# A change to a kernel

A Trainium2 kernel in Tile. Each change is traced through the code before it is run; then its result is given, and at the end why.

## The reference

~~~python
import jax, jax.numpy as jnp
from jax import lax
import numpy as np
D_MODEL = 1024
BATCH = 1
SEQ = 2048
DEPTH = 1
N_META = 16
BLOCK = 128
PAD = BLOCK - N_META
HEAD_DIM = 64
SB_HEADS = 8
SB_WIDTH = SB_HEADS * HEAD_DIM
SWA_Q_HEADS = 16
SWA_KV_HEADS = 2
SWA_GROUP = SWA_Q_HEADS // SWA_KV_HEADS
SWA_WIDTH = SWA_Q_HEADS * HEAD_DIM
SWA_KV_WIDTH = SWA_KV_HEADS * HEAD_DIM
WINDOW = 128
ROPE_THETA = 10000.0
RMS_EPS = 1e-6
SPLITS = (SB_WIDTH, SB_WIDTH, SB_WIDTH, SWA_WIDTH, SWA_KV_WIDTH, SWA_KV_WIDTH, SB_WIDTH, SWA_WIDTH, D_MODEL, D_MODEL)
IN_COLS = sum(SPLITS)
kernel_name = "hybrid_stickbreak_swa_sink_gated"
def rms_norm(x, g):
    xf = x.astype(jnp.float32)
    y = xf * lax.rsqrt(jnp.mean(xf * xf, axis=-1, keepdims=True) + RMS_EPS)
    return (y * g.astype(jnp.float32)).astype(x.dtype)
def rope(x, pos):
    half = HEAD_DIM // 2
    inv = ROPE_THETA ** (-jnp.arange(half, dtype=jnp.float32) / half)
    ang = pos.astype(jnp.float32)[:, None] * inv[None, :]
    cos = jnp.cos(ang)[None, :, None, :]
    sin = jnp.sin(ang)[None, :, None, :]
    x1 = x[..., :half].astype(jnp.float32)
    x2 = x[..., half:].astype(jnp.float32)
    out = jnp.concatenate([x1 * cos - x2 * sin, x2 * cos + x1 * sin], axis=-1)
    return out.astype(x.dtype)
def stick_breaking_attention(q, k, v, valid):
    B, L, H, d = q.shape
    scale = d ** -0.5
    outs = []
    for blk in range(L // BLOCK):
        q0 = blk * BLOCK
        end = q0 + BLOCK
        z = jnp.einsum('bqhd,bkhd->bhqk', q[:, q0:end], k[:, :end],
                       preferred_element_type=jnp.float32) * scale
        t = q0 + jnp.arange(BLOCK)
        s = jnp.arange(end)
        mask = (s[None, :] < t[:, None]) & valid[None, :end]
        log_beta = jax.nn.log_sigmoid(z)
        log_1m = jnp.where(mask, log_beta - z, 0.0)
        rev = lax.cumsum(log_1m, axis=3, reverse=True)
        suffix = jnp.concatenate([rev[..., 1:], jnp.zeros_like(rev[..., :1])], axis=-1)
        w = jnp.where(mask, jnp.exp(log_beta + suffix), 0.0)
        outs.append(jnp.einsum('bhqk,bkhd->bqhd', w.astype(v.dtype), v[:, :end]))
    return jnp.concatenate(outs, axis=1)
def sliding_window_sink_attention(q, k, v, sinks, valid):
    B, L, Hq, d = q.shape
    nb = L // BLOCK
    scale = d ** -0.5
    qb = q.reshape(B, nb, BLOCK, SWA_KV_HEADS, SWA_GROUP, d)
    def band(t):
        tb = t.reshape(B, nb, BLOCK, SWA_KV_HEADS, d)
        prev = jnp.pad(tb[:, :-1], ((0, 0), (1, 0), (0, 0), (0, 0), (0, 0)))
        return jnp.concatenate([prev, tb], axis=2)
    kb, vb = band(k), band(v)
    vblk = valid.reshape(nb, BLOCK)
    kvalid = jnp.concatenate([jnp.pad(vblk[:-1], ((1, 0), (0, 0)), constant_values=False), vblk], axis=1)
    scores = jnp.einsum('bnqhgd,bnkhd->bnhgqk', qb, kb,
                        preferred_element_type=jnp.float32) * scale
    diff = (BLOCK + jnp.arange(BLOCK))[:, None] - jnp.arange(2 * BLOCK)[None, :]
    mask = ((diff >= 0) & (diff < WINDOW))[None] & kvalid[:, None, :]
    scores = jnp.where(mask[None, :, None, None], scores, -jnp.inf)
    sink = sinks.astype(jnp.float32).reshape(SWA_KV_HEADS, SWA_GROUP)[None, None, :, :, None, None]
    sink = jnp.broadcast_to(sink, scores.shape[:-1] + (1,))
    probs = jax.nn.softmax(jnp.concatenate([scores, sink], axis=-1), axis=-1)[..., :-1]
    o = jnp.einsum('bnhgqk,bnkhd->bnqhgd', probs.astype(v.dtype), vb)
    return o.reshape(B, L, Hq * d)
def setup_inputs(seed: int = 0) -> dict:
    key = jax.random.key(seed)
    ks = jax.random.split(key, 10)
    f32 = jnp.float32
    x = jax.random.normal(ks[0], (BATCH, SEQ, D_MODEL), f32)
    meta_tokens = jax.random.normal(ks[1], (N_META, D_MODEL), f32)
    norm_gain = 1.0 + 0.02 * jax.random.normal(ks[2], (DEPTH, D_MODEL), f32)
    w_in = jax.random.normal(ks[3], (DEPTH, D_MODEL, IN_COLS), f32) * D_MODEL ** -0.5
    w_branch_sb = jax.random.normal(ks[4], (DEPTH, SB_WIDTH, D_MODEL), f32) * SB_WIDTH ** -0.5
    w_branch_swa = jax.random.normal(ks[5], (DEPTH, SWA_WIDTH, D_MODEL), f32) * SWA_WIDTH ** -0.5
    w_out = jax.random.normal(ks[6], (DEPTH, D_MODEL, D_MODEL), f32) * D_MODEL ** -0.5
    attn_sinks = jax.random.normal(ks[7], (DEPTH, SWA_Q_HEADS), f32)
    final_norm_gain = 1.0 + 0.02 * jax.random.normal(ks[8], (D_MODEL,), f32)
    return {"x": x, "meta_tokens": meta_tokens, "norm_gain": norm_gain, "w_in": w_in,
            "w_branch_sb": w_branch_sb, "w_branch_swa": w_branch_swa, "w_out": w_out,
            "attn_sinks": attn_sinks, "final_norm_gain": final_norm_gain}
def reference(x, meta_tokens, norm_gain, w_in, w_branch_sb, w_branch_swa, w_out, attn_sinks, final_norm_gain):
    B = x.shape[0]
    meta = jnp.broadcast_to(meta_tokens[None].astype(x.dtype), (B, N_META, D_MODEL))
    pad = jnp.zeros((B, PAD, D_MODEL), x.dtype)
    h = jnp.concatenate([pad, meta, x], axis=1)
    L = h.shape[1]
    idx = jnp.arange(L)
    valid = idx >= PAD
    pos = idx - PAD
    offsets = [int(o) for o in np.cumsum(SPLITS)[:-1]]
    for l in range(DEPTH):
        xn = rms_norm(h, norm_gain[l])
        proj = xn @ w_in[l]
        sb_q, sb_k, sb_v, sw_q, sw_k, sw_v, sb_z, sw_z, g_sb, g_sw = jnp.split(proj, offsets, axis=-1)
        o_sb = stick_breaking_attention(sb_q.reshape(B, L, SB_HEADS, HEAD_DIM),
                                        sb_k.reshape(B, L, SB_HEADS, HEAD_DIM),
                                        sb_v.reshape(B, L, SB_HEADS, HEAD_DIM), valid).reshape(B, L, SB_WIDTH)
        q = rope(sw_q.reshape(B, L, SWA_Q_HEADS, HEAD_DIM), pos)
        k = rope(sw_k.reshape(B, L, SWA_KV_HEADS, HEAD_DIM), pos)
        o_sw = sliding_window_sink_attention(q, k, sw_v.reshape(B, L, SWA_KV_HEADS, HEAD_DIM),
                                             attn_sinks[l], valid)
        y_sb = (o_sb * jax.nn.silu(sb_z)) @ w_branch_sb[l]
        y_sw = (o_sw * jax.nn.silu(sw_z)) @ w_branch_swa[l]
        merged = jax.nn.sigmoid(g_sb) * y_sb + jax.nn.sigmoid(g_sw) * y_sw
        h = h + merged @ w_out[l]
    return rms_norm(h, final_norm_gain)[:, BLOCK:]
_drawn_inputs = setup_inputs
def setup_inputs(seed=0):
    import zlib
    import numpy as np
    out = dict(_drawn_inputs(seed))
    spreads = {}
    factors = {'meta_tokens': 4.942, 'norm_gain': 8.0, 'attn_sinks': 8.0, 'final_norm_gain': 3.0}
    for name, (base, spread) in spreads.items():
        noise = np.random.default_rng([zlib.crc32(name.encode()), seed]).standard_normal(out[name].shape)
        drawn = base * np.exp(spread * noise) if base else spread * noise
        out[name] = __import__('jax').numpy.asarray(drawn.astype(out[name].dtype))
    for name, factor in factors.items():
        out[name] = (out[name] * factor).astype(out[name].dtype)
    return out
~~~

## The kernel

This version passes the check below. Parts that the changes do not touch are left out, as marked.

~~~python
from contextlib import ExitStack
import concourse.bass as bass
import concourse.tile as tile
from concourse import mybir
from concourse._compat import with_exitstack
F32 = mybir.dt.float32
F32R = mybir.dt.float32r
I32 = mybir.dt.int32
AF = mybir.ActivationFunctionType
ALU = mybir.AluOpType
AX = mybir.AxisListType
PSUM = bass.MemoryType.PSUM
DRAM = bass.MemoryType.DRAM
P = 128
D = 1024
KT = D // P
SEQ = 2048
NM = 16
GT = 512
# ... lines 20 to 22 left out
LT = (6, 5)
XS = 4
# ... lines 25 to 29 left out
ULAG = 3
AB = 6
QW = 6.0
SB = 4
# ... lines 34 to 39 stand in the diff
    return ap.bitcast(F32)
@with_exitstack
def tile_kernel(ctx, tc, x, xt, meta, metat, gain, w_in, w_sb, w_sw, w_out, sinks, fgain,
                cost, sint, ident_c, sel_c, out):
    nc = tc.nc
    V, A, G, T = nc.vector, nc.scalar, nc.gpsimd, nc.tensor
    def DMA(dst, src):
        return nc.sync.dma_start(*(t.bitcast(F32) if t.dtype == F32R else t for t in (dst, src)))
    ctx.enter_context(tc.manual_schedule(engines={mybir.EngineType.PE}))
    cp = ctx.enter_context(tc.tile_pool(name="const", bufs=1, side="left"))
    dp = ctx.enter_context(tc.tile_pool(name="dram", bufs=1, space=DRAM))
# ... lines 51 to 60 left out
    cp.tile([P, 88], F32, name="pad")
# ... lines 62 to 89 left out
    vsplit, hsplit = [False], [True]
# ... lines 91 to 101 left out
    def evac_split(h, l, acc, scale=1.0):
        A.activation(h, acc, AF.Copy, scale=scale)
        V.scalar_tensor_tensor(l, acc, scale, f32(h), op0=ALU.mult, op1=ALU.subtract)
    def rsqrt(r, ssq, pool, mid=lambda: None, t=None):
        V.tensor_scalar(ssq, ssq, 1.0 / D, EPS, op0=ALU.mult, op1=ALU.add)
        A.activation(r, ssq, AF.Ln)
        A.activation(r, r, AF.Exp, scale=-0.5)
        mid()
        if t is None:
            t = pool.tile([P, 4], F32, tag="nwt", name="nwt", bufs=2)[:r.shape[0], :r.shape[1]]
        V.tensor_tensor(t, r, r, op=ALU.mult)
        V.tensor_tensor(t, t, ssq, op=ALU.mult)
        V.tensor_scalar(t, t, -0.5, 1.5, op0=ALU.mult, op1=ALU.add)
        V.tensor_tensor(r, r, t, op=ALU.mult)
    clock = [0.0]
    def weave(main, side, ratio, credit=0.0):
        for c in main:
            clock[0] += c
            credit = min(credit + c * ratio, 6.0)
            while credit > 0:
                n = next(side, None)
# ... lines 123 to 127 left out
                    break
                credit -= n
        return credit
# ... lines 131 to 136 stand in the diff
    wp = ctx.enter_context(tc.tile_pool(name="w", bufs=1, side="right"))
    kept = {}
    put_off, ready = [], {}
    def load(c0, w=w_in):
        raw = wp.tile([P, KT, P], F32, tag="raw", name="raw", bufs=2)[:, :w.shape[2], :]
        DMA(raw, w[c0 // P])
        return raw
    def weights(c0, w=w_in, raw=None, split=split, keep=True):
        if c0 in ready:
            return ready.pop(c0)
# ... lines 147 to 178 left out
        V.tensor_tensor(a, a, b, op=ALU.mult)
        h, l = ring(), ring()
        A.copy(h, a)
        V.tensor_tensor(l, a, f32(h), op=ALU.subtract)
# ... lines 183 to 188 left out
        V.tensor_tensor(t, h, l, op=ALU.mult)
        h, l = h.bitcast(F32R), l.bitcast(F32R)
        A.copy(h, t)
        V.tensor_tensor(l, t, f32(h), op=ALU.subtract)
# ... lines 193 to 195 left out
        V.tensor_tensor(l, t, f32(h), op=ALU.subtract)
# ... lines 197 to 206 left out
        for name, kk, g in (("b11", k, ga), ("b21", k + HK, ga), ("t1", k, gb), ("b22", k + HK, gb)):
# ... lines 208 to 210 left out
        b11, b21, b12, b22 = (stg() for _ in names)
# ... lines 212 to 217 left out
        t3 = free()
        V.tensor_tensor(t3, b22, b12, op=ALU.subtract)
        V.tensor_tensor(b12, b12, b11, op=ALU.subtract)
        part_split(*blk["t1", k], b12)
        part_split(*blk["b22", k], b22)
        V.tensor_tensor(b22, b22, b12, op=ALU.subtract)
        V.tensor_tensor(b21, b21, b22, op=ALU.subtract)
# ... lines 225 to 243 left out
        one, two = raws
# ... lines 245 to 247 left out
        V.tensor_tensor(r, low[0], low[1], op=ALU.add)
        V.tensor_tensor(q, r, one[0], op=ALU.subtract)
        yield
        w = fill(r, q)
        V.tensor_tensor(q, one[1], q, op=ALU.subtract)
        V.tensor_tensor(r, one[0], low[0], op=ALU.subtract)
# ... lines 254 to 257 left out
        V.tensor_tensor(r, low2[0], low2[1], op=ALU.add)
        V.tensor_tensor(q, r, two[0], op=ALU.subtract)
        yield
        w = fill(r, low[1])
        V.tensor_tensor(r, two[1], q, op=ALU.subtract)
        yield w
        w = fill(q, r)
        V.tensor_tensor(q, two[0], low2[0], op=ALU.subtract)
# ... lines 266 to 268 left out
        ga, gb = groups
        n, m = iter(range(14)), iter(range(14))
        def product(acc, w, name, start=False, stop=False):
# ... lines 272 to 285 left out
        def close(d, z, w):
            gt = gate_of(d, ga)
            product(z, w, "t4", stop=True)
            t = part[d, ga] = new(d, ga)
            V.tensor_tensor(t, z, gt, op=ALU.mult)
# ... lines 291 to 295 left out
        rest = lambda: None
# ... lines 297 to 356 left out
    def finish(ringl, blk, away, blocks, ahead):
        cp = cst.enter_context(tc.tile_pool(name="wb", bufs=1, side="right"))
        banks = iter(range(1 << 30))
# ... lines 360 to 444 left out
                    u = wp.tile([P, KT, P], F32, tag=tag, name="other", bufs=3).rearrange("p k c -> p (k c)")
# ... lines 446 to 507 left out
        hand = ExitStack()
        for half, groups in enumerate(halves):
# ... lines 510 to 532 left out
            def gate_of(d, g):
                more_gates(3)
                key, gt = loaded_gates.pop(0)
                assert key == (d, g), (key, d, g)
                return gt
            def fetch_away(keys, ring):
                with tc.issue_after(loaded[0]) if half else ExitStack():
                    for key in keys:
                        blk[key] = ring(), ring()
                        DMA(f32(blk[key][1]), away[key])
# ... lines 543 to 558 left out
            def before(n):
# ... lines 560 to 562 left out
                if n == 0:
                    more_gates(2)
                    if half == 0:
                        fetch_away(sorted(away)[:1], ringr)
                    got["low2"] = load_low(3)
# ... lines 568 to 576 stand in the diff
                    gen[0].send((got["low2"], next_sum))
                if n == 2:
                    ahead.append(next(gen[0]))
                if n == 3:
                    ahead.append(next(gen[0]))
                    got["low"] = load_low(5)
                if n == 4:
                    ahead.append(next(gen[0]))
                    got["two"] = quarters(load(6 * P, w_sw))
                    second[0] = weight_blocks((got["one"], got["two"]), got["low"], next_sum)
# ... lines 587 to 594 left out
                if n == 8:
                    ahead.append(next(second[0]))
                    next(second[0])
                    second[0].send((got["low2"], next_sum))
                if n in (9, 10, 11):
                    ahead.append(next(second[0]))
                for f in after:
                    f()
                del after[:]
            first_of, after = [], []
            second = [None]
# ... lines 606 to 612 stand in the diff
                    if half:
                        keys = [(t, k) for t in ("t3", "t4") for k in range(HK)]
                    a, b = ((0, 3, 5, 7), (0, 2, 4, 8))[half][n - 1:n + 1]
                    late_splits(*keys[a:b])
                elif n in (4, 5, 6, 7 + half):
                    other_branch((4, 5, 6, 7 + half).index(n), groups[0], ringr)
                elif n in (9, 11, 12, 13):
                    other_branch((9, 11, 12, 13).index(n), groups[1], ringl)
            in_r = {(d, ga) for d in ((0, 2, 3, 4, 6), (0, 2, 3))[half]} | {(2, gb)}
            new = lambda d, g: (ringr if (d, g) in in_r else ringl)(F32)
            if half == 0:
                hand.enter_context(tc.manual_schedule(engines={mybir.EngineType.Activation, mybir.EngineType.DVE}))
            rest = [branch_by_pairs(groups, blk, ahead, part, bank, new, gate_of, before, during, half == 1)]
# ... lines 626 to 631 left out
            for d, g in [(d, g) for ds in ([0, 1], *([d] for d in range(2, 8))) for g in groups for d in ds]:
# ... lines 633 to 638 left out
                rest = []
                gt = small("gt", 3)
# ... lines 641 to 655 left out
            for g in groups:
                for t0 in range(0, 4, 2):
                    res, ssq, scaled_by = {}, {}, {}
                    pair = cp.tile([P, 2, 2], F32, tag="ssq", name="ssq2", bufs=4)
                    def normed(*ts, g=g, t0=t0, pair=pair, res=res):
# ... lines 661 to 663 left out
                        rs = cp.tile([P, 2], F32, tag="rs", name="rs2", bufs=4)[:, :len(ts)]
# ... lines 665 to 675 left out
                    for ch, t in order if paired else sorted(order, key=lambda o: o[1]):
# ... lines 677 to 681 left out
                        ts = slice(t * P, (t + 1) * P)
                        last = end and t == 3
                        if ch == 0:
                            ssq[t] = pair[:, t - t0]
                        sum_of = ssq[t][:, ch:ch + 1]
                        if last:
                            rf = scaled_by[ch] = small("a", AB)
                        for i, c in enumerate((slice(0, GT // 2), slice(GT // 2, GT)) if last and ch else (slice(0, GT),)):
                            acc = bank()[:, :c.stop - c.start]
                            for k in range(KT):
                                (mh, ml), (wh, wl) = merged[k, g], wo[k, ch]
                                T.matmul(acc, lhsT=mh[:, ts], rhs=wh[:, c], start=k == 0, stop=False)
                                T.matmul(acc, lhsT=mh[:, ts], rhs=wl[:, c], start=False, stop=False)
                                T.matmul(acc, lhsT=ml[:, ts], rhs=wh[:, c], start=False, stop=k == KT - 1)
                            r = res[t][:, cs][:, c]
                            V.tensor_tensor(r, acc, r, op=ALU.add)
                            if last:
                                V.tensor_tensor(rf[:, c], r, fg[:, cs][:, c], op=ALU.mult)
                            if i:
# ... lines 701 to 708 stand in the diff
                        if (end or final) and ch and t == t0:
                            normed(t)
                        if not ch or t == t0 or final or not paired:
                            next(side, None)
                        if ch and not paired:
                            normed(t)
                        if last:
                            if ch == 0:
                                s0 = cp.tile([P, 1], F32, tag="rs", name="rs2", bufs=4)
                                V.tensor_scalar(s0, ssq[t][:, 0:1], 1.0 / D, EPS, op0=ALU.mult, op1=ALU.add)
# ... lines 719 to 725 left out
                    for t in (t0, t0 + 1):
                        row = g * GT + t * P
                        if end and t == 3:
                            s1 = sum_of
                            rs, u = (cp.tile([P, 1], F32, tag="rs", name="rs2", bufs=4) for _ in range(2))
# ... lines 731 to 743 left out
    tp = fst.enter_context(tc.tile_pool(name="tmp", bufs=1, side="right"))
    xh, xl = {}, {}
    for tag, shape, n in (("ssq", [P, 2, 4], 3), ("rs", [P, 4], 2), ("rs8", [P, 8], 1), ("nwt", [P, 4], 2)):
        for _ in range(n):
            tp.tile(shape, F32, tag=tag, name=tag, bufs=n)
    def tmp(dt=F32, rows=P):
        return tp.tile([rows, GT], dt, tag="tmp", name="tmp", bufs=9)
    def ring_x(dt=F32):
        return tp.tile([P, GT], dt, tag="xs", name="xs", bufs=XS)
    def sums():
        return tp.tile([P, 2, 4], F32, tag="ssq", name="ssq", bufs=3)
# ... lines 755 to 762 left out
    def scales(ssq, rows, n, tag="rs", mid=lambda: None):
        V.tensor_tensor(ssq[:rows, 0, :n], ssq[:rows, 0, :n], ssq[:rows, 1, :n], op=ALU.add)
        rs = tp.tile([P, 4], F32, tag=tag, name="rs", bufs=2)
# ... lines 766 to 768 left out
        acc = ps("t")
# ... lines 770 to 772 left out
    def scale_rows(rs, rb=None):
        if rb is None:
            rb = tp.tile([P, GT], F32, tag="rb", name="rb", bufs=1)
        A.copy(rb, spread(rs, P, 4))
        return rb
    def x_tiles(key, n):
        xh[key] = xp.tile([P, KT, GT], F32R, tag=f"xh{n}", name="xh")
        xl[key] = xp.tile([P, KT, GT], F32R, tag=f"xl{n}", name="xl")
    def normal(g, k, t, rb):
        V.scalar_tensor_tensor(t, t, gn[:, k:k + 1], rb, op0=ALU.mult, op1=ALU.mult)
# ... lines 783 to 791 stand in the diff
            drain(normal(g, k, t, rb))
    def prep_meta(rs):
        t = ring_x()[:, :KT * NM].rearrange("p (k t) -> p k t", k=KT)
        DMA(t, metat.rearrange("(k p) t -> p k t", p=P))
        rows = spread(rs, NM, 1)
        V.tensor_tensor(t, t, gn.unsqueeze(2).to_broadcast([P, KT, NM]), op=ALU.mult)
        V.tensor_tensor(t, t, rows.unsqueeze(1).to_broadcast([P, KT, NM]), op=ALU.mult)
# ... lines 799 to 801 left out
    def gemm(acc, w, g, more=False, low_last=False):
# ... lines 803 to 821 left out
    def meta_cols(ms, bank="o"):
# ... lines 823 to 825 left out
    def col_tile(w, g, use, first=False, bank="g", mbank="o"):
        acc = ps(bank)
        pm = None
        yield from gemm(acc, w, g, first)
        if first:
            pm = ps(mbank)
            gemm_meta(pm, w)
        use(g, acc, None if pm is None else meta_sum(pm))
        yield 0.65
# ... lines 835 to 873 left out
        V.tensor_tensor(lv, mv, f32(hv), op=ALU.subtract)
# ... lines 875 to 884 left out
    def sb_v(p):
        def use(g, acc, ms):
# ... lines 887 to 894 left out
            def rows():
# ... lines 896 to 898 left out
                hl = tr.rearrange("p (b a d) -> p a b d", b=4, a=2)
# ... lines 900 to 906 left out
            def meta():
# ... lines 908 to 925 left out
            if g % 2 == 0:
                for a, t in enumerate(vfirst):
                    r = slice(64 * a, 64 * a + 64)
                    G.tensor_copy(t[r, p], vf[r, p])
        return weights(C_SBV + p * P), use, "back"
    def gate(c0, dst, silu):
        def use(g, acc, ms):
            e = tmp()
            A.activation(e, acc, AF.Sigmoid)
            if silu:
# ... lines 936 to 946 stand in the diff
                yield from lagged(col_tile(w, g, use))
    def lagged(gen):
        for n, c in enumerate(gen):
            yield c
            if n in (2, 4, 6):
                flush({2: soon, 4: late, 6: pending}[n])
    waiting = []
    def then(f):
        if hold[0]:
            waiting.append(f)
# ... lines 957 to 964 stand in the diff
        sel = sp.tile([P, 2, P], I32, name="sel")
        for tag, shape, n in (("q", [P, 2, GT], QB), *((t, [P, 4, P], 1) for t in ("ph", "pl", "pm")), ("os", [P, 2, GT], 1)):
            for _ in range(n):
# ... lines 968 to 970 left out
        if half == 0:
# ... lines 972 to 1140 left out
    def stick(groups, bp):
        kt, vc = {}, {}
        rows_of = {}
        lt = LT[groups[0] == 0]
# ... lines 1145 to 1241 left out
        def values():
            h, g, v, wh, wl, first, last = av_todo.pop(0)
# ... lines 1244 to 1251 left out
            if last:
                p, a = divmod(h, 2)
                u = tmp()
# ... lines 1255 to 1260 left out
        steps = [(h, g, n, j) for h in range(8) for g in reversed(groups) for n in range(4 - g) for j in range(4)]
        n = len(steps)
        turned = []
# ... lines 1264 to 1270 stand in the diff
                turned.append(s)
                yield 0.43
                h, g, step, i = steps[t]
# ... lines 1274 to 1284 left out
    HK = KT // 2
# ... lines 1286 to 1288 left out
    def part(g, k):
        return f32(xh[g][:, k, :]), f32(xl[g][:, k, :])
    def step_back(t, k, g, k1, g1, e):
        (h0, l0), (h1, l1) = part(g, k), part(g1, k1)
        V.tensor_tensor(t, h0, h1, op=ALU.subtract)
        V.tensor_tensor(e, l0, l1, op=ALU.subtract)
        V.tensor_tensor(t, t, e, op=ALU.add)
# ... lines 1296 to 1299 left out
    def combined(ga, gb, pool, short, firsts, thirds):
        t2, t3, t4 = [tuple(pool.tile([P, HK, GT], F32R, tag=f"{n}{s}", name=f"{n}{s}") for s in "hl")
                      for n in ("t2", "t3", "t4")]
        t1 = (xh[gb], xl[gb])
        def steps():
            rest = lambda: None
            for k, s in enumerate(firsts):
                (h21, l21), (h22, l22) = (part(g, k + HK) for g in (ga, gb))
                u, w = tmp(), tmp()
                V.tensor_tensor(u, h22, s, op=ALU.subtract)
                rest()
                V.tensor_tensor(u, u, l22, op=ALU.add)
                A.copy(t2[0][:, k, :], u)
                V.tensor_tensor(w, h21, u, op=ALU.subtract)
                V.tensor_tensor(w, w, l21, op=ALU.add)
                A.copy(t4[0][:, k, :], w)
                V.tensor_tensor(t2[1][:, k, :], u, f32(t2[0][:, k, :]), op=ALU.subtract)
                def rest(k=k, w=w):
                    V.tensor_tensor(t4[1][:, k, :], w, f32(t4[0][:, k, :]), op=ALU.subtract)
                yield
            rest()
        def last():
            more = [step_back(tmp(), k + HK, gb, k, gb, tmp()) for k in range(len(thirds), HK)]
            for k in range(HK):
                put(t1, k, firsts[k])
# ... lines 1325 to 1330 stand in the diff
            raws.append(load(c0))
            whole.append(weights(c0, raw=raws[-1]))
            yield
        a11, a12, a21, a22 = (r[:, j:j + HK, :] for r in raws for j in (0, HK))
        r1, r2, r3, r4 = (tmp().rearrange("p (k c) -> p k c", k=HK) for _ in range(4))
        s2, s1, s3, s4 = ([pool.tile([P, HK, P], F32R, tag="s" + i, name="s" + i, bufs=SB) for i in "hl"] for _ in range(4))
        V.tensor_tensor(r1, a21, a22, op=ALU.add)
        V.tensor_tensor(r2, r1, a11, op=ALU.subtract)
        if begin:
            A.copy(s2[0], r2)
            A.copy(s1[0], r1)
        V.tensor_tensor(r3, a11, a21, op=ALU.subtract)
# ... lines 1343 to 1348 stand in the diff
        for (h, l), r in ((s2, r2), (s1, r1), (s3, r3), (s4, r4)):
            if not begin:
                A.copy(h, r)
            if r is not r2 or not begin:
                V.tensor_tensor(l, r, f32(h), op=ALU.subtract)
        (h1, l1), (h2, l2) = whole
        out.extend([(h1[:, :HK, :], l1[:, :HK, :]), (h1[:, HK:, :], l1[:, HK:, :]), (h2[:, HK:, :], l2[:, HK:, :]),
                    s1, s2, s3, s4])
    def sums_ahead(gs_, rs, short):
        ssqs = [sums() for _ in gs_]
# ... lines 1359 to 1369 left out
        rsqrt(rs, t, tp, t=u)
    def gate_pairs(ga, gb, pairs, pool, sums_x, nxt, ordered, along, between):
        t1, t2, t3, t4 = sums_x[:4]
        b11, b21 = ((xh[ga][:, j:j + HK, :], xl[ga][:, j:j + HK, :]) for j in (0, HK))
        b22 = xh[gb][:, HK:, :], xl[gb][:, HK:, :]
        banks = iter(range(1 << 30))
# ... lines 1376 to 1383 left out
        def add(t, acc, u):
# ... lines 1385 to 1393 left out
        for n, ((_, cdst, csilu), (_, ddst, dsilu)) in enumerate(pairs):
            a11, a12, a22, s1, s2, s3, s4 = nxt
            end = n + 1 == len(pairs)
            if n and not end:
                nxt = []
                drain(pair_weights(pairs[n + 1][0][0], pairs[n + 1][1][0], pool, nxt))
# ... lines 1400 to 1404 left out
            if not n:
                nxt = []
                ordered()
                drain(pair_weights(pairs[1][0][0], pairs[1][1][0], pool, nxt))
# ... lines 1409 to 1414 left out
            p5 = product(s1, t1)
            add(v, p5, u)
            add(v, p3, v)
            gate_out(cdst[gb], v, csilu)
            add(u, product(s3, t3), u)
            add(w, p5, u)
            gate_out(ddst[gb], w, dsilu)
            add(u, p4, u)
            gate_out(ddst[ga], u, dsilu)
    sbt = [lambda p=p, f=f: f(p) for f, p in ((sb_k, 0), (sb_k, 1), (sb_q, 0), (sb_v, 0), (sb_v, 1), (sb_q, 1),
# ... lines 1425 to 1431 stand in the diff
    hand.enter_context(tc.manual_schedule(engines={mybir.EngineType.DVE}))
    queue = ExitStack()
    queue.enter_context(tc.manual_schedule(engines={mybir.EngineType.SP}))
    with (tc.tile_pool(name="start", bufs=1, side="left") as bp,
          tc.manual_schedule(engines={mybir.EngineType.Activation})):
        hsplit[0] = vsplit[0] = True
        raws, accs, ms = [], {}, [None] * 3
        def unscaled(g, k, t, fetch=True):
            if fetch:
                DMA(t, xt[g, k])
# ... lines 1442 to 1450 left out
        def products(g, n, tag):
            accs[g, n] = ps(tag)
            drain(gemm(accs[g, n], ts[n][0], ("u", g), low_last=(g, n) == (g0, 0)))
# ... lines 1454 to 1473 left out
            def rest():
                A.copy(wh[:, b], raw[:, b])
                G.tensor_tensor(wl[:, b], raw[:, b], f32(wh[:, b]), op=ALU.subtract)
# ... lines 1477 to 1482 left out
        raws.extend(bp.tile([P, GT], F32, tag="raw0", name="raw0", bufs=KT) for k in range(KT))
# ... lines 1484 to 1487 left out
        ts = [sbt[0]()]
# ... lines 1489 to 1510 left out
        drain(metas)
        rs = scales(ssq0, P, 4)
# ... lines 1513 to 1549 left out
        vsplit[0] = False
# ... lines 1551 to 1568 left out
        for k in range(0, KT, 2):
            in_turns(*(normal(g1, j, new[j], rb1) for j in (k, k + 1)))
            if k == 0:
                for j in (6, 7):
                    new.append(ring_x())
                    DMA(new[j], xt[g1, j])
                for n in (0, 2):
                    DMA(msd[n // 2], ms[n])
    held = pending[:]
# ... lines 1578 to 1594 stand in the diff
                for j, t in put_off:
                    DMA(j, t)
                put_off = None
                queue.close()
            q = [[lambda p=p: sw_q(p) for p in (2 * s, 2 * s + 1)] for s in range(4)]
            steps = [(s, g) for s in range(4) for g in groups]
            if m:
                (wk, use_k, _), (wv, use_v, _), (wq, use_q, _) = sw_k(), sw_v(), sw_q(0)
                hold[0] = True
                drain(col_tile(wk, g0, use_k), col_tile(wv, g0, use_v), col_tile(wq, g0, use_q, bank="z"))
                flush(waiting)
                drain(lagged(col_tile(wk, g1, use_k, True, "o", "t")))
# ... lines 1607 to 1609 left out
                drain(col_tile(wv, g1, use_v, True, "z", "t"))
                pending.append(lambda: flush(waiting))
                back = tp.tile([P, GT], F32, tag="rb", name="back", bufs=1)
# ... lines 1613 to 1615 left out
                hand.close()
                vsplit[0] = False
                drain(tiles_by_tile(q[0][1:], groups[:1]))
                vsplit[0] = True
                late.extend(meta_k)
                pending.append(lambda: pending.extend(held))
            else:
                for mk, gs_ in ((sw_k, groups), (sw_v, groups), *((f, groups[:1]) for f in q[0])):
                    w, use, _ = mk()
# ... lines 1625 to 1631 stand in the diff
            weave(main, side, 4 * 2.15 / 20.8 * SR[half])
# ... lines 1633 to 1640 stand in the diff
        with tc.tile_pool(name=f"sb{half}", bufs=1, side="left") as bp:
# ... lines 1642 to 1649 stand in the diff
                hsplit[0] = vsplit[0] = True
                plain = [mk() for mk in gts[rest:rest + 2]]
            drain(side)
        if half == 0:
            with tc.tile_pool(name="fast", bufs=1, side="left") as bp:
                pairs = list(zip(specs[0][-FAST::2], specs[0][-FAST + 1::2]))
                sums_x = combined(*groups, bp, short, *early)
                byhand = ExitStack()
                byhand.enter_context(tc.manual_schedule(engines={mybir.EngineType.DVE}))
                with tc.manual_schedule(engines={mybir.EngineType.Activation}):
                    for n in range(PLAIN):
                        w, use, _ = plain[n]
                        for g in groups:
                            next(sums_x[4])
                            if n + 1 == PLAIN and g == groups[1]:
                                drain(first_pair)
                            drain(lagged(col_tile(w, g, use)))
                        if n + 2 < PLAIN:
                            plain.append(gts[rest + n + 2]())
                        elif n + 2 == PLAIN:
                            nxt = []
                            first_pair = pair_weights(pairs[0][0][0], pairs[0][1][0], bp, nxt, True)
                            next(first_pair)
                    drain(sums_x[4])
                    sums_x[5]()
                rs = tp.tile([P, 8], F32, tag="rs8", name="rs", bufs=1)
                rs0, rs1 = rs[:, :4], rs[:, 4:]
# ... lines 1677 to 1683 stand in the diff
            def pieces():
                made = [ringl(F32) for _ in range(43)]
                ring = slots([*(t.bitcast(F32R) for t in made[4:]), wm[0], wm[1], columns(vm[:, 0:2])])
                four = slots([squarish(t) for t in made[:4]])
                low = four(), four()
                its = [outputs_blocks(blk, away, k, *halves[0], ring, ring_x, tmp) for k in range(HK)]
                next(its[0])
                yield
                for k in range(HK):
                    if k + 1 < HK:
# ... lines 1694 to 1710 left out
            side = pieces()
            byhand = ExitStack()
# ... lines 1713 to 1715 left out
            for mk in (*gts[rest + 1:], None):
                if mk:
                    made_w.append(mk())
                w, use, _ = made_w.pop(0)
                for g in groups:
                    drain(lagged(col_tile(w, g, use)))
# ... lines 1722 to 1733 left out
    half = 32
# ... lines 1735 to 1767 left out
~~~

## The check

Each version is built for the chip and then run in the instruction-level simulator with its race detector on. The run must end, and the outputs must be finite and agree with the reference within bounds. A version can fail by a data race, a semaphore race, a deadlock, NaN or inf, wrong values, a read of memory that it has not written, or a refusal by the build. The simulator fills memory that was never written with NaN and refuses most reads of bytes that still belong to an earlier tile. Tile gives a tile its slot at its first write; tiles of one tag take their slots in the order in which the code first writes them, while other ready work may be reordered; a deadlock over slots is found when the kernel is built.

## Change 1, to the kernel above

~~~diff
--- before.py
+++ after.py
@@ -34,6 +34,7 @@
 FAST = 16
 IDLE = 13
 PLAIN = 2
+FIRST = (2.0, 3.0)
 C_SBQ, C_SBK, C_SBV, C_SWQ, C_SWK, C_SWV, C_SBZ, C_SWZ, C_GSB, C_GSW = (
     0, 512, 1024, 1536, 2560, 2688, 2816, 3328, 4352, 5376)
 def f32(ap):
@@ -131,6 +132,11 @@
     def chain(*gens):
         for g in gens:
             yield from g
+    def mixed(main, other, places):
+        for n, c in enumerate(main):
+            if n in places:
+                next(other, None)
+            yield c
     def drain(*gens):
         for _ in chain(*gens):
             pass
@@ -568,9 +574,11 @@
                     if half == 0:
                         fetch_away(sorted(away)[1:], ringr)
                     else:
-                        fetch_away([(t, k) for t in ("t3", "t4") for k in range(HK)], ringl)
+                        fetch_away([("t3", k) for k in range(HK)], ringl)
                     ahead.append(next(gen[0]))
                 if n == 1:
+                    if half:
+                        fetch_away([("t4", k) for k in range(HK)], ringl)
                     ahead.append(next(gen[0]))
                     next(gen[0])
                     got["one"] = quarters(load(4 * P, w_sw))
@@ -606,7 +614,7 @@
             def during(n):
                 if half and n == 0:
                     late_splits(("b22", 2), ("b22", 3))
-                if half and n == 4:
+                if half and n == 7:
                     outputs_left.pop()()
                 if n in (1, 2, 3):
                     keys = sorted(away)
@@ -701,8 +709,7 @@
                                 s2 = cp.tile([P, 1], F32, tag="rs", name="rs2", bufs=4)
                                 V.tensor_scalar(s2, sum_of, 1.0 / D, s0, op0=ALU.mult, op1=ALU.add)
                                 s0, sum_of = s2, cp.tile([P, 2], F32, tag="ssq", name="ssq2", bufs=4)[:, 0:1]
-                            sq = cp.tile([P, GT], mybir.dt.bfloat16, tag="gt", name="sq", bufs=3)
-                            A.activation(sq[:, c], r, AF.Square, accum_out=sum_of)
+                            A.activation(acc, r, AF.Square, accum_out=sum_of)
                         if (g, t, ch) == (groups[0], 0, 0):
                             for k in range(KT):
                                 out_weights(k, 1)
@@ -783,9 +790,10 @@
         A.copy(xh[g][:, k, :], t)
         yield
         V.tensor_tensor(xl[g][:, k, :], t, f32(xh[g][:, k, :]), op=ALU.subtract)
+    rbs = {}
     def prep(g, rs):
         x_tiles(g, g % 2)
-        rb = scale_rows(rs)
+        rb = rbs[g] = scale_rows(rs)
         for k in range(KT):
             t = ring_x()
             DMA(t, xt[g, k])
@@ -936,11 +944,11 @@
                 V.tensor_tensor(e, acc, e, op=ALU.mult)
             DMA(dst[g], e)
         return weights(c0), use, False
-    def tiles_by_tile(makes, groups, meta=False):
+    def tiles_by_tile(makes, groups, meta=False, bank="g"):
         for mk in makes:
             w, use, wants = mk()
             for n, g in enumerate(reversed(groups) if wants == "back" else groups):
-                yield from lagged(col_tile(w, g, use, meta and wants and n == 0))
+                yield from lagged(col_tile(w, g, use, meta and wants and n == 0, bank))
     def by_group(ts, groups):
         for g in groups:
             for w, use, _ in ts:
@@ -957,8 +965,10 @@
         else:
             f()
     hold = [False]
+    kk_of = []
     def window(half, groups, sp):
         kk = sp.tile([P, 4, 9 * P], F32R, name="kk")
+        kk_of[:] = [kk]
         vv = sp.tile([P, 9, 2, P], F32R, name="vv")
         ct = sp.tile([P, 2 * GT], F32, name="ct")
         sn = sp.tile([P, 2 * GT], F32, name="sn")
@@ -1264,7 +1274,7 @@
         for s in range(n + lt + 3):
             if s < n:
                 row(*steps[s])
-                yield 0.45 if s >= lt else 1.31
+                yield 0.45 if s >= lt else FIRST[half]
             t = s - lt
             if 0 <= t < n:
                 turn(*steps[t])
@@ -1325,6 +1335,58 @@
             for k, t in enumerate(thirds + more):
                 put(t3, k, t)
         return t1, t2, t3, t4, steps(), last
+    def combined_anew(ga, gb, rs, pool, short):
+        ts = [tuple(pool.tile([P, HK, GT], F32R, tag=f"{n}{s}", name=f"{n}{s}") for s in "hl")
+              for n in ("t1", "t2", "t3", "t4")]
+        put_by = []
+        def steps():
+            x_tiles(gb, gb % 2)
+            rb = scale_rows(rs, short())
+            bs = [short(), short(), *(ring_x() for _ in range(HK)), tmp(), tmp()]
+            for k in range(KT):
+                DMA(bs[k], xt[gb, k])
+            last = iter(())
+            for k in range(KT):
+                one = normal(gb, k, bs[k], rb)
+                next(one)
+                drain(last)
+                last = one
+                if k == HK - 1:
+                    yield
+            drain(last)
+            yield
+            lows = []
+            def low_part(keep=0):
+                if len(lows) > keep:
+                    h, l, t = lows.pop(0)
+                    V.tensor_tensor(l, t, f32(h), op=ALU.subtract)
+            def high_part(n, k, t):
+                h, l = (p[:, k, :] for p in ts[n])
+                A.copy(h, t)
+                (lows if n else put_by).append((h, l, t))
+            for k in range(HK):
+                (h11, l11), (h21, l21) = part(ga, k), part(ga, k + HK)
+                b12, b22 = bs[k], bs[k + HK]
+                a, c = tmp(), tmp()
+                V.tensor_tensor(a, b22, b12, op=ALU.subtract)
+                V.tensor_tensor(b12, b12, h11, op=ALU.subtract)
+                high_part(2, k, a)
+                low_part(1)
+                V.tensor_tensor(b12, b12, l11, op=ALU.subtract)
+                high_part(0, k, b12)
+                low_part(1)
+                V.tensor_tensor(b22, b22, b12, op=ALU.subtract)
+                yield
+                high_part(1, k, b22)
+                V.tensor_tensor(c, h21, b22, op=ALU.subtract)
+                low_part(1)
+                V.tensor_tensor(c, c, l21, op=ALU.add)
+                yield
+                high_part(3, k, c)
+            while lows:
+                low_part()
+            yield
+        return (*ts, put_by, steps())
     def pair_weights(c, d, pool, out, begin=False):
         raws, whole = [], []
         for c0 in (c, d):
@@ -1343,6 +1405,7 @@
         if begin:
             A.copy(s3[0], r3)
             V.tensor_tensor(s2[1], r2, f32(s2[0]), op=ALU.subtract)
+            yield
         V.tensor_tensor(r4, a12, r2, op=ALU.subtract)
         if begin:
             A.copy(s4[0], r4)
@@ -1425,7 +1488,7 @@
                                               (sb_k, 2), (sb_v, 2), (sb_q, 2), (sb_k, 3), (sb_v, 3), (sb_q, 3))]
     sbz, swz, gsb, gsw = ([(c + p * P, dst[p], dst in (zs, zw)) for p in range(len(dst))]
                           for c, dst in ((C_SBZ, zs), (C_SWZ, zw), (C_GSB, gs), (C_GSW, gw)))
-    specs = (gsb + gsw[:6] + swz + sbz + gsw[6:], gsb[:4] + swz + gsb[4:] + gsw + sbz)
+    specs = (gsb + gsw[:6] + swz + sbz + gsw[6:], gsb[:4] + sbz + gsb[4:] + gsw)
     halves = ([2, 3], [0, 1])
     g0, g1 = halves[0]
     hand = ExitStack()
@@ -1578,17 +1641,41 @@
     del pending[:]
     for half, groups in enumerate(halves):
         gts = [lambda spec=spec: gate(*spec) for spec in specs[half]]
+        if half == 1:
+            with tc.tile_pool(name="fast1", bufs=1, side="left") as bp:
+                byhand, hand = ExitStack(), ExitStack()
+                byhand.enter_context(tc.manual_schedule(engines={mybir.EngineType.DVE}))
+                hand.enter_context(tc.manual_schedule(engines={mybir.EngineType.Activation}))
+                vsplit[0] = True
+                ts = [mk() for mk in sbt[:3]]
+                *sums_x, late_lows, side = combined_anew(*groups, rs1, bp, short)
+                pairs = list(zip(swz[::2], swz[1::2]))
+                nxt = []
+                first_pair = pair_weights(pairs[0][0][0], pairs[0][1][0], bp, nxt, True)
+                side = chain(mixed(side, first_pair, (6, 7, 9)), first_pair)
+                next(side)
+                ts.append(gts.pop(0)())
+                many = iter((1, 2, 1, 2, 2, 2, 1, 2))
+                banks = iter("gzgzgzgz")
+                for tiles in (ts[:3], ts[3:]):
+                    for g in groups:
+                        for w, use, _ in tiles:
+                            drain(lagged(col_tile(w, g, use, bank=next(banks))))
+                            for _ in range(next(many)):
+                                next(side, None)
+                drain(side)
+                def rest():
+                    for h, l, t in late_lows:
+                        V.tensor_tensor(l, t, f32(h), op=ALU.subtract)
+                    byhand.close()
+                hand.close()
+                gate_pairs(*groups, pairs, bp, sums_x, nxt, rest, iter(()), lambda: None)
+            mid.close()
         with tc.tile_pool(name=f"swa{half}", bufs=1, side="left") as sp:
             m = half == 0
             begun = []
             few = 2 if m else 3
             vsplit[0] = True
-            if not m:
-                ts = [mk() for mk in sbt[:3]]
-                rs = rs1
-            if not m:
-                prep(groups[1], rs)
-                drain(by_group(ts, groups[:1]), by_group(ts, groups[1:]))
             sw_k, sw_v, sw_q, attend, ending, sel = window(half, groups, sp)
             if m:
                 late_consts(sel)
@@ -1625,7 +1712,8 @@
                     for g in gs_:
                         drain(lagged(col_tile(w, g, use, bank=("g", "z")[len(begun) % 2])))
                         begun.append(g)
-            drain(tiles_by_tile(sbt[3:4], groups, m))
+                A.activation(tp.tile([P, 4], F32, tag="nwt", name="nwt", bufs=2)[:, :1], f32(kk_of[0][:, 0, :1]), AF.Exp, scale=0.0)
+            drain(tiles_by_tile(sbt[3:4], groups, m, "g" if m else "t"))
             main = chain(*[chain(tiles_by_tile(q[s], [g]), tiles_by_tile(sbt[3 + j:4 + j], groups, m))
                            for j, (s, g) in enumerate(steps) if j], tiles_by_tile([sbt[11], *gts[:few]], groups, m))
             side = attend()
@@ -1633,8 +1721,8 @@
             ending.append(1)
             drain(side)
             flush_all()
-        mid = ExitStack()
         if half == 0:
+            mid = ExitStack()
             tt = mid.enter_context(tc.tile_pool(name="mid", bufs=1, side="left"))
             short = lambda: tt.tile([P, GT], F32, tag="tt", name="tt", bufs=3)
             early = first_sums(*groups, short)
@@ -1642,8 +1730,8 @@
             hsplit[0] = vsplit[0] = False
             side = stick(groups, bp)
             drain(tiles_by_tile(gts[few:few + 1], groups))
-            rest = 28 - FAST - PLAIN if half == 0 else 23
-            cost_sb = 8 * sum(4 * (4 - g) for g in groups) * 1.31 + 16 * 0.33 + LT[half] * 0.86
+            rest = 28 - FAST - PLAIN if half == 0 else 14
+            cost_sb = 8 * sum(4 * (4 - g) for g in groups) * 1.31 + 16 * 0.33 + LT[half] * (FIRST[half] - 0.45)
             ratio = cost_sb / ((rest - few - 1) * 10.4)
             weave(tiles_by_tile(gts[few + 1:rest], groups), side, ratio)
             if half == 0:
@@ -1677,7 +1765,6 @@
                 gate_pairs(*groups, pairs, bp, sums_x, nxt, byhand.close, sums_ahead(halves[1], rs, short),
                            lambda: prep(halves[1][0], rs0))
                 hsplit[0] = False
-            mid.close()
         else:
             ringl = rings()
             blk, away = {}, {}
~~~

### Trace

1. Hunks in order.
   - `FIRST` and `mixed` are new, a constant and a generator.
   - In `finish`, the `t4` fetch moves from `before(0)` to `before(1)`, and `outputs_left.pop()()` moves from product 4 to product 7.
   - The final Square goes to `acc` (PSUM) instead of a bf16 `sq` of tag `gt`.
   - `rbs` records the row scale, `tiles_by_tile` takes a bank, and `kk_of` holds `kk`.
   - The first yield in `stick` uses `FIRST[half]`.
   - `combined_anew` is new: eight tiles t1..t4 h/l, plus `short`, `xs` and `tmp` tiles. `pair_weights` yields once more.
   - `specs[1]` loses `swz`.
   - A `fast1` phase is added for half 1 and the old `prep` is removed there.
   - A one-column Exp reads `kk`. `rest` becomes 14. `mid` now closes later.

2. Gate count. `specs[1]` is now 4+4+4+8 = 20 entries, and `gts.pop(0)` leaves 19. The slices are `gts[:3]`, `gts[3:4]`, `gts[4:14]`, and at the end `gts[15:]`, which is four. Before there were 28 entries with `rest` 23, and `gts[24:]` was four. The unseen use of `gts[rest]` keeps its place. The eight `swz` tiles come as four pairs through `gate_pairs`. Every gate is produced once.

3. Generator counts. `steps()` yields once at k=3, once after the x tiles, twice for each of four k, and once last: 11 items, 0 to 10. `next(side)` takes item 0. There are 3·2 + 1·2 = 8 tiles, matched by eight entries of `many` and eight letters of `banks`. After tile 1 comes item 1, so both halves of x are normalised before group 1's first tile, the fourth. After tile 4 come items 5 and 6, and item 6 triggers the first `next(first_pair)`; item 7 triggers the second and item 9 the third. The tail of `chain` takes the rest of `first_pair`, so `nxt` has all seven entries before `gate_pairs`.

4. Is x for group 1 read before it is written? `x_tiles(gb, gb % 2)` makes `xh[1]`, `xl[1]`, and each `normal` writes the high part, then the low part after its yield. `drain(last)` closes the previous low, and the final `drain(last)` closes k=7. Group 0 was prepared in half 0 by `prep(halves[1][0], rs0)`. `rs1` is the second half of the `rs8` tile. All are traced ahead of their matmuls.

5. The algebra. a = b22−b12 goes to t3. b12 − h11 − l11 goes to t1. b22 minus that goes to t2. h21 − t2 + l21 goes to t4. The old `combined` has t2 = b22 − s and t4 = b21 − t2, with s the t1 sum: the same. b12 and b22 are full fp32 values after `normal`, which scales in place, so no low part is missing. b11, b21 and b22 in `gate_pairs` still come from `xh`/`xl`, which nothing overwrites here.

6. Low parts. `high_part` with n = 0 stores into `put_by`, and the others go to `lows`. `low_part(1)` keeps one pending, and the final loop empties them. t1's lows are written by `rest`, passed as `ordered`. The printed `p5 = product(s1, t1)` comes after `ordered()`. Products in left-out lines before it cannot be checked. The tiles behind `put_by` are bs[0..3]: two `tt` and two `xs`. Neither tag is needed again before `rest`, as `along` is empty and `between` does nothing. Whether `along` is advanced with a default is left out.

7. Slots. `tt` has 3: the row scale and two x tiles. `xs` has 4, all taken. `tmp` has 9: bs[6], bs[7], a and c per k, evacuation tiles, then r1..r4. At item 9 the a and c tiles of early k are already released by their lows. No request needs a tile whose last reader comes later in the manual streams. The `raw` tag holds the first pair's two tiles until r4 is formed, and no third load precedes that.

8. Weight slots. `ts[:3]` are held while a fourth, `gts.pop(0)()`, is built before any matmul of them. Tiles c and d are built after tiles 4 and 5, so four sets are live. With three slots and manual ACT and DVE, the fourth set's write would wait for tile 4, which needs x written later: a cycle. The slot count, and whether a repeated column is brought by DMA, are left out. `gate_pairs` also builds the next pair while the current pair's two sets are in use, but not under manual ACT. This stays open as the main deadlock risk.

9. Space. t1..t4 h/l are 8 tiles × 8192 = 65536 bytes. Tags `sh` and `sl` are 2 × 4 × 2048 = 16384. `mid` is 6144. The sum is 88064. The later phase of half 1 makes 43 ring tiles of 2048 = 88064, beside the same x, tmp and weight pools. The new peak equals one that already fits. Pool nesting holds: `fast1` closes, then `mid`, then `swa1` opens.

10. Square into PSUM. `acc` is fp32 and has the same width as `r`. ScalarE may write 4-byte PSUM data by the Trainium skill's PSUM page. The vector read of `acc` precedes it through `r`, and Tile serialises the bank. The next user's `start` matmul overwrites it. The value is never read. The accumulator output is fp32.

11. The Exp on `kk_of[0][:, 0, :1]` reads column 0 of the `kk` of half 1, all partitions, and writes a `nwt` tile nobody reads. Who writes column 0 is in left-out lines of `window`. The attention reads block 0, which suggests that it is filled, but whether before this point is not printed. A read before the write would fail the check as a read of memory that it has not written.

12. `finish`. `during(1)` and `during(2)` split keys 0 to 4, all t3. `during(3)` splits t4, which is fetched in `before(1)`. The order holds. The moved `outputs_left` is one call either way. Bank `"t"` for `sbt[3]` in half 1 is a tag already used by col tiles.

13. Weighing. No printed line gives a certain fault. The counts, algebra and space agree. The riskiest new access is the t1 low part written late, closed by `ordered()` ahead of `p5`. The fourth weight set and the `kk` column remain as possibilities. A pass is forecast.

Verdict before the run: it passes the check (chance of passing: 66 in 100).

### Result

The version passed the check. It also gave the right result on a Trainium2 chip.

## Why change 1 passed

A near version produced NaN or inf:

~~~text
NonfiniteError: gw0_0_226 has 65536 nan elements, 100%
~~~

From that version to this one (the hunks that bear on the fault; 15 others are left out):

~~~diff
--- before.py
+++ after.py
@@ -1426,5 +1489,5 @@
     sbz, swz, gsb, gsw = ([(c + p * P, dst[p], dst in (zs, zw)) for p in range(len(dst))]
                           for c, dst in ((C_SBZ, zs), (C_SWZ, zw), (C_GSB, gs), (C_GSW, gw)))
-    specs = (gsb + gsw[:6] + swz + sbz + gsw[6:], gsb[:4] + swz + gsw[4:] + sbz)
+    specs = (gsb + gsw[:6] + swz + sbz + gsw[6:], gsb[:4] + sbz + gsb[4:] + gsw)
     halves = ([2, 3], [0, 1])
     g0, g1 = halves[0]
@@ -1579,4 +1642,34 @@
     for half, groups in enumerate(halves):
         gts = [lambda spec=spec: gate(*spec) for spec in specs[half]]
+        if half == 1:
+            with tc.tile_pool(name="fast1", bufs=1, side="left") as bp:
+                byhand, hand = ExitStack(), ExitStack()
+                byhand.enter_context(tc.manual_schedule(engines={mybir.EngineType.DVE}))
+                hand.enter_context(tc.manual_schedule(engines={mybir.EngineType.Activation}))
+                vsplit[0] = True
+                ts = [mk() for mk in sbt[:3]]
+                *sums_x, late_lows, side = combined_anew(*groups, rs1, bp, short)
+                pairs = list(zip(swz[::2], swz[1::2]))
+                nxt = []
+                first_pair = pair_weights(pairs[0][0][0], pairs[0][1][0], bp, nxt, True)
+                side = chain(mixed(side, first_pair, (6, 7, 9)), first_pair)
+                next(side)
+                ts.append(gts.pop(0)())
+                many = iter((1, 2, 1, 2, 2, 2, 1, 2))
+                banks = iter("gzgzgzgz")
+                for tiles in (ts[:3], ts[3:]):
+                    for g in groups:
+                        for w, use, _ in tiles:
+                            drain(lagged(col_tile(w, g, use, bank=next(banks))))
+                            for _ in range(next(many)):
+                                next(side, None)
+                drain(side)
+                def rest():
+                    for h, l, t in late_lows:
+                        V.tensor_tensor(l, t, f32(h), op=ALU.subtract)
+                    byhand.close()
+                hand.close()
+                gate_pairs(*groups, pairs, bp, sums_x, nxt, rest, iter(()), lambda: None)
+            mid.close()
         with tc.tile_pool(name=f"swa{half}", bufs=1, side="left") as sp:
             m = half == 0
@@ -1643,6 +1731,6 @@
             side = stick(groups, bp)
             drain(tiles_by_tile(gts[few:few + 1], groups))
-            rest = 28 - FAST - PLAIN if half == 0 else 15
-            cost_sb = 8 * sum(4 * (4 - g) for g in groups) * 1.31 + 16 * 0.33 + LT[half] * 0.86
+            rest = 28 - FAST - PLAIN if half == 0 else 14
+            cost_sb = 8 * sum(4 * (4 - g) for g in groups) * 1.31 + 16 * 0.33 + LT[half] * (FIRST[half] - 0.45)
             ratio = cost_sb / ((rest - few - 1) * 10.4)
             weave(tiles_by_tile(gts[few + 1:rest], groups), side, ratio)
~~~

The place most easily broken was which gate columns half 1 writes to DRAM. In this version `specs[1]` is `gsb[:4] + sbz + gsb[4:] + gsw`, which is 4 + 4 + 4 + 8 = 20 entries. The eight `swz` entries come separately through `pairs = list(zip(swz[::2], swz[1::2]))`. Together they make all 28.

After `gts.pop(0)`, 19 remain. They are consumed as 3, 1, 10 (`gts[4:14]`), the entry at `rest` = 14, and four in `gts[rest + 1:]`. The use of `gts[rest]` is in left-out lines.

The near version had `gsb[:4] + swz + gsw[4:] + sbz`, also 20 entries, with `rest` 15. Its slices used up that list (15, the one at `rest`, and four), but the diff adds the whole pair phase, so the near version had no second source of gates. 20 of 28 were written: `gsw[:4]` and `gsb[4:]` were never written for groups 0 and 1. The message names `gw0_0`, likely gate `gw` tile 0 of group 0. Its 65536 elements are 128 × 512, the whole tile, and all are NaN, as never-written memory is in the simulator. The rule, fill with NaN, comes from the check's description.

Inside the new phase, `next(side, None)` completes the x sums and the first pair's weights. `ordered()` writes the late t1 lows before the printed `p5 = product(s1, t1)`.

The trace in hindsight. The forecast was right. Step 2 decided it: 20 entries plus eight `swz` gates, with the pop and the slices counted, is exactly what the near version lacked. 

Recounted: eleven items from `steps()`, `many` and `banks` of eight each, 65536 + 16384 + 6144 = 88064 = 43 × 2048. Step 9's sum covers only the printed tiles; any tile that `gate_pairs` takes from the pool is in left-out lines.

Steps 6, 8 and 11 rested on left-out lines. The result settles their doubts: no earlier product read unwritten t1 lows, the weight slots did not deadlock, and column 0 of `kk` raised no error.

To carry over. When a change moves some gates out of a spec list into another phase, match the set of destinations written in each half against all those read later; slices that use up the list do not show that every destination is covered.
